# A change to a kernel

A Trainium2 kernel in raw Bass. Each change is traced through the code before it is run; then its result is given, and at the end why.

## The inputs

From the reference program:

~~~python
D_MODEL = 2048
BATCH = 1
SEQ = 256
DEPTH = 1
HEAD_DIM = 128
N_MIX_HEADS = D_MODEL // HEAD_DIM
NSA_HEADS = N_MIX_HEADS // 2
NSA_KV_GROUPS = 2
NSA_HPG = NSA_HEADS // NSA_KV_GROUPS
NSA_CMP_STRIDE = 16
NSA_CMP_LEN = 2 * NSA_CMP_STRIDE
NSA_SEL_BLOCK = 64
NSA_TOPN = 16
NSA_WINDOW = 512
NSA_FORCE_BONUS = 1.0e4
MOBA_HEADS = N_MIX_HEADS - NSA_HEADS
MOBA_BLOCK = 256
MOBA_TOPK = 3
Q_BLK = 64
MEM_LEN = 256
XA_HEADS = 4
XA_DIM = 128
PEER_HEADS = 8
PEER_NKEYS = 128
PEER_NEXPERTS = PEER_NKEYS * PEER_NKEYS
PEER_QDIM = 256
PEER_TOPK = 16
PEER_TOK_BLK = 128
DN_ALPHA = (2 * DEPTH) ** 0.25
DN_BETA = (8 * DEPTH) ** -0.25
LN_EPS = 1e-5
NSA_Q_COLS = NSA_HEADS * HEAD_DIM
NSA_KV_COLS = NSA_KV_GROUPS * HEAD_DIM
NSA_GATE_COLS = NSA_HEADS * 3
MOBA_COLS = MOBA_HEADS * HEAD_DIM
IN_SPLITS = [NSA_Q_COLS] + [NSA_KV_COLS] * 6 + [NSA_GATE_COLS] + [MOBA_COLS] * 3
IN_COLS = sum(IN_SPLITS)
kernel_name = 'nsa_moba_peer_deepnorm_hybrid'
def setup_inputs(seed: int = 0) -> dict:
    key = jax.random.key(seed)
    ks = jax.random.split(key, 24)
    nrm = lambda k, shape, s: jax.random.normal(k, shape, jnp.float32) * s
    L = DEPTH
    return {
        'x': nrm(ks[0], (BATCH, SEQ, D_MODEL), 1.0),
        'mem': nrm(ks[1], (BATCH, MEM_LEN, D_MODEL), 1.0),
        'w_in': nrm(ks[2], (L, D_MODEL, IN_COLS), D_MODEL ** -0.5),
        'cmp_pe_k': nrm(ks[3], (L, NSA_CMP_LEN, HEAD_DIM), 0.1),
        'cmp_w1_k': nrm(ks[4], (L, NSA_CMP_LEN, HEAD_DIM, HEAD_DIM), (NSA_CMP_LEN * HEAD_DIM) ** -0.5),
        'cmp_w2_k': nrm(ks[5], (L, HEAD_DIM, HEAD_DIM), HEAD_DIM ** -0.5),
        'cmp_pe_v': nrm(ks[6], (L, NSA_CMP_LEN, HEAD_DIM), 0.1),
        'cmp_w1_v': nrm(ks[7], (L, NSA_CMP_LEN, HEAD_DIM, HEAD_DIM), (NSA_CMP_LEN * HEAD_DIM) ** -0.5),
        'cmp_w2_v': nrm(ks[8], (L, HEAD_DIM, HEAD_DIM), HEAD_DIM ** -0.5),
        'w_out': nrm(ks[9], (L, NSA_Q_COLS + MOBA_COLS, D_MODEL), DN_BETA * (NSA_Q_COLS + MOBA_COLS) ** -0.5),
        'ln1_g': 1.0 + nrm(ks[10], (L, D_MODEL), 0.01),
        'ln1_b': nrm(ks[11], (L, D_MODEL), 0.01),
        'xa_wq': nrm(ks[12], (L, D_MODEL, XA_HEADS * XA_DIM), D_MODEL ** -0.5),
        'xa_wkv': nrm(ks[13], (L, D_MODEL, 2 * XA_HEADS * XA_DIM), D_MODEL ** -0.5),
        'xa_wo': nrm(ks[14], (L, XA_HEADS * XA_DIM, D_MODEL), DN_BETA * (XA_HEADS * XA_DIM) ** -0.5),
        'ln2_g': 1.0 + nrm(ks[15], (L, D_MODEL), 0.01),
        'ln2_b': nrm(ks[16], (L, D_MODEL), 0.01),
        'peer_wq': nrm(ks[17], (L, D_MODEL, PEER_HEADS * PEER_QDIM), D_MODEL ** -0.5),
        'peer_subkeys': nrm(ks[18], (L, PEER_HEADS, 2, PEER_NKEYS, PEER_QDIM // 2), (PEER_QDIM // 2) ** -0.5),
        'peer_u': nrm(ks[19], (L, PEER_NEXPERTS, D_MODEL), D_MODEL ** -0.5),
        'peer_v': nrm(ks[20], (L, PEER_NEXPERTS, D_MODEL), DN_BETA),
        'ln3_g': 1.0 + nrm(ks[21], (L, D_MODEL), 0.01),
        'ln3_b': nrm(ks[22], (L, D_MODEL), 0.01),
    }
def setup_inputs(seed=0):
    import zlib
    import numpy as np
    out = dict(_drawn_inputs(seed))
    spreads = {}
    factors = {'cmp_pe_k': 7.832, 'ln3_g': 5.529, 'ln3_b': 5.651}
    for name, (base, spread) in spreads.items():
        noise = np.random.default_rng([zlib.crc32(name.encode()), seed]).standard_normal(out[name].shape)
        drawn = base * np.exp(spread * noise) if base else spread * noise
        out[name] = __import__('jax').numpy.asarray(drawn.astype(out[name].dtype))
    for name, factor in factors.items():
        out[name] = (out[name] * factor).astype(out[name].dtype)
    return out
~~~

## The kernel

This version passes the check below. Parts that the changes do not touch are left out, as marked.

~~~python
from contextlib import ExitStack
import concourse.bass as bass
from concourse import mybir
F32 = mybir.dt.float32
F32R = mybir.dt.float32r
U32 = mybir.dt.uint32
ALU = mybir.AluOpType
ACT = mybir.ActivationFunctionType
AX_X = mybir.AxisListType.X
P = 128
T = 256
TT = T // P
D = 2048
KO = D // P
NQ = D // 512
HD = 128
NSA_H, MOBA_H, GROUPS = 8, 8, 2
CMP_STRIDE, CMP_LEN = 16, 32
N_CMP = T // CMP_STRIDE - 1
XA_H = 4
PEER_H, NKEYS, TOPK = 8, 128, 16
SCALE = float(HD) ** -0.5
ALPHA = 2.0 ** 0.25
EPS = 1e-5
MASKED = -1.0e30
TAKEN = -3.0e38
SLOPES = [2.0 ** (-(i + 1) / 2.0) for i in range(16)]
S_KC = 0
S_NQ = 8
S_GATE = 16
S_V = 17
S_MQK = 29
S_WOUT = 45
S_XK = 61
S_XV = 65
S_XQ = 69
S_XO = 73
S_PQ = 77
S_U0 = 93
CHUNKS = 128
S_V0 = S_U0 + CHUNKS
N_SLOTS = S_V0 + CHUNKS
R = 4
# ... lines 44 to 57 stand in the diff
BUFS = 3
N_NQ, N_GATE, N_MQK, N_XK, N_XQ, N_PQ, N_U = 8, 16, 17, 33, 37, 41, 57
B_KS, B_KW, B_NQ, B_MQ = 0, 2, 4, 12
A_X = 4
A_MIX = A_X + 4
A_MEM = A_MIX + 4
A_H1 = A_MEM + 8
A_XO = A_H1 + XA_H
A_H2 = A_XO + 8
W1K_AT, W1V_AT = 5, 14
W_LO, W_PAIR, W_TWICE, W_COLS = 256, 384, 448, 512
UNITS = 24
DEEP = 3
HALF = CHUNKS // 2
RU = 6
RAW = 5
RH = 3
RW = 4
GROWS_AT = (16, 28)
GROWS_AFTER = (11, 22)
KEPT = 3
ENDING = CHUNKS - KEPT
QUAD = 4
# ... lines 81 to 93 stand in the diff
def in_units(k):
    return IN_QUADS + (IN_U - IN_QUADS) * (k + 1 - QUADS_S) // (CHUNKS - QUADS_S)
def in_chunks(m):
    rest = FIRST + 2 * GATHERS - in_units(CHUNKS - 1)
    done = in_units(CHUNKS - 1) + min(rest, rest * (m + 1) // (ENDING - 4))
    if done > WGELU_ROW and m < WGELU_AT + 2:
        return WGELU_ROW
    return done
def first_token(c):
    return NU - P + sum(CLASSES[:c])
def first_set(c):
    return sum(SETS[:c])
def quads_ahead(k):
    if k < CHOICE_S:
        return 0
    return min(DENSE_Q, ((k - CHOICE_S + 1) * KO - 1) // STEPS + 1)
def chunks_ahead(n):
    return CHOICE_S + n * STEPS // KO
LAST_UNIT = (CHUNKS,) * RU + (CHOICE_S - 1,) * 3 + (20,) + (CHOICE_S - 2,) * 2
RU_ALL = len(LAST_UNIT)
RU_FRONT = 4
def u_places():
    places, uses, held = [], [0] * RU_ALL, {}
    for u in range(CHUNKS):
        open_to = [b for b in range(RU_ALL) if u <= LAST_UNIT[b]]
        free = [b for b in open_to if b not in held]
        b = free[0] if free else min(open_to, key=held.get)
        places.append((b, held.get(b), uses[b]))
        uses[b] += 1
        held[b] = u
    return places, uses
U_PLACES, U_USES = u_places()
def v_places():
    places, uses, held = [], U_USES[:RAW] + [0] * len(GROWS_AT), {}
    for u, (b, _, _) in enumerate(U_PLACES):
        if b < RAW:
            held[b] = u - CHUNKS
    for c in range(CHUNKS):
        grown = [RAW + i for i, at in enumerate(GROWS_AT) if c >= at]
# ... lines 133 to 139 left out
class Steps:
    def __init__(self, eng, sem):
        self.eng, self.sem, self.n = eng, sem, 0
    def done(self, ins):
        ins.then_inc(self.sem, 1)
# ... lines 145 to 147 left out
def build(nc, a):
    with ExitStack() as ctx:
        def sb(name, shape, dt=F32, c=ctx):
            return c.enter_context(nc.sbuf_tensor(name, shape, dt))
        def sem(name):
            return ctx.enter_context(nc.semaphore(name))
        bank = [ctx.enter_context(nc.psum_tensor(f"bank{i}", [P, 512], F32)) for i in range(8)]
        with ExitStack() as c0:
            ring_raw = sb("ring_raw", [P, R, 2048], c=c0)
            ring_hi = sb("ring_hi", [P, R, 2048], F32R, c0)
            ring_lo = sb("ring_lo", [P, R, 2048], F32R, c0)
            act_split = sb("act_split", [P, KO, 2, T], F32R, c0)
        with ExitStack() as c0:
            slots = sb("slots", [P, RU, 2048], c=c0)
            w_front = sb("w_front", [P, HALF, ND], c=c0)
            rows = sb("rows", [P, BUFS, D], c=c0)
            hrow = sb("hrow", [P, D], c=c0)
        with ExitStack() as c0:
            sb("below_extra", [P, RU + 2, 2048], c=c0)
            front_slots = sb("front_slots", [P, RU_FRONT, 2048], c=c0)
        with ExitStack() as c0:
            low_slots = sb("low_slots", [P, RAW, 2048], F32R, c0)
            high_b = sb("high_b", [P, 2048], F32R, c0)
            with ExitStack() as c2:
                grown = sb("grown", [P, len(GROWS_AT), 2048], c=c2)
            low_grown = sb("low_grown", [P, len(GROWS_AT), 2048], F32R, c0)
            hend = sb("hend", [P, TT, D], c=c0)
            gb3 = sb("gb3", [P, 2, D], c=c0)
        sb("below_ident", [P, 4 * R * 2048])
        ident = sb("ident", [P, P])
        stats = sb("stats", [P, TT, NQ, 6])
        mv2 = sb("mv2", [P, TT, 2])
        rstd = sb("rstd", [P, TT])
        sb("fill", [P, 74])
        with ExitStack() as c0:
            act_raw = sb("act_raw", [P, KO, T], c=c0)
        with ExitStack() as c0:
            CW = T + 16
            cmpT = sb("cmpT", [P, 4, CW], F32, c0)
            hidT = sb("hidT", [P, 2, 32], F32, c0)
            pe_raw = sb("pe_raw", [P, 2, CMP_LEN], F32, c0)
            w2 = sb("w2", [P, 2, P], F32, c0)
            quarters = sb("quarters", [P, 2, P], F32, c0)
            join = sb("join", [P, 32], F32, c0)
        with ExitStack() as c0:
            heads = sb("heads", [P, KO, T], c=c0)
        with ExitStack() as c0:
            oh1 = sb("oh1", [P, HOTS, QUAD, P], c=c0)
            oh2 = sb("oh2", [P, HOTS, QUAD, P], c=c0)
            idxT = sb("idxT", [P, 3, T], c=c0)
            spread_w = sb("spread_w", [P, len(CLASSES), P], c=c0)
        with ExitStack() as c0:
            w_split = sb("w_split", [P, RW, W_COLS], F32R, c0)
            high_a = sb("high_a", [P, 2048], F32R, c0)
        with ExitStack() as c0:
            spill_slots = sb("spill_slots", [P, 2, 2048], c=c0)
        hres = sb("hres", [P, TT, D])
        with ExitStack() as c1:
            with ExitStack() as c2:
                sb("below_w1", [P, 12, T], c=c2)
                w1 = sb("w1", [P, 2, 2048], c=c2)
            qkT = sb("qkT", [P, 28, T], c=c1)
            vN = sb("vN", [P, TT, 1536], c=c1)
            dist = sb("dist", [P, 384], c=c1)
            distc = sb("distc", [P, TT, NSA_H, 16], c=c1)
            maskc = sb("maskc", [P, TT, NSA_H, 16], c=c1)
            pT = sb("pT", [P, 2, 384], c=c1)
            zc = sb("zc", [P, TT, NSA_H, 16], c=c1)
            pc = sb("pc", [P, TT, NSA_H, 16], c=c1)
            pcT = sb("pcT", [P, T], c=c1)
            vcm = sb("vcm", [P, NSA_H, P], c=c1)
            kcT = sb("kcT", [P, 32], c=c1)
            gates = sb("gates", [P, TT, NSA_H, 3], c=c1)
            mc = sb("mc", [P, TT, NSA_H], c=c1)
            dc = sb("dc", [P, TT, NSA_H], c=c1)
            nm = sb("nm", [P, DEEP, 2], c=c1)
            rs = sb("rs", [P, DEEP, 2], c=c1)
            rr = sb("rr", [P, DEEP, 2], c=c1)
            with ExitStack() as c2:
                blocks = sb("blocks", [P, CMP_LEN, 32], c=c2)
            with ExitStack() as c2:
                hid_m = sb("hid_m", [P, NSA_H, P], F32, c2)
            with ExitStack() as c2:
                z = sb("z", [P, DEEP, 384], c=c2)
            gateT = pcT
        with ExitStack() as c1:
            mem_raw = sb("mem_raw", [P, KO, T], c=c1)
            with ExitStack() as c2:
                pq_first = sb("pq_first", [P, 2, 2048], F32R, c2)
            with ExitStack() as c2:
                pq = sb("pq", [P, 16, T], c=c2)
                sv = sb("sv", [P, 16, TOPK], c=c2)
                si = sb("si", [P, 16, TOPK], U32, c2)
                sif = sb("sif", [P, 16, TOPK], F32, c2)
                tv = sb("tv", [P, TT, PEER_H, TOPK], c=c2)
                tj = sb("tj", [P, PEER_H, TOPK], U32, c2)
                tji = sb("tji", [P, 2, PEER_H, TOPK], U32, c2)
                tjf = sb("tjf", [P, 2, PEER_H, TOPK], F32, c2)
                tjs = sb("tjs", [P, 2, PEER_H, TOPK], F32, c2)
                pick = sb("pick", [P, TT, 3, PEER_H, TOPK], c=c2)
                eixf = sb("eixf", [P, PAIRS], c=c2)
                eix = sb("eix", [P, PAIRS], U32, c2)
                gsum = sb("gsum", [P, TT, PEER_H], c=c2)
                subk = sb("subk", [P, 16, P], c=c2)
                sc = sb("sc", [P, 16, P], c=c2)
            xk = sb("xk", [P, XA_H, T], c=c1)
            xv = sb("xv", [P, TT, 512], c=c1)
            xq = sb("xq", [P, XA_H, T], c=c1)
            xp = sb("xp", [P, XA_H, 512], c=c1)
            xpT = sb("xpT", [P, 2, 512], c=c1)
            xm = sb("xm", [P, XA_H, 2], c=c1)
            xr = sb("xr", [P, XA_H, 2], c=c1)
            gb = sb("gb", [P, 2, D], c=c1)
        with ExitStack() as c2:
            sb("below_cross", [P, 15008], c=c2)
            bcross = sb("bcross", [P, 2, T], c=c2)
        with ExitStack() as c2:
            high_c = sb("high_c", [P, 2048], F32R, c2)
        h2T = sb("h2T", [P, KO, NU])
        iota_row = sb("iota_row", [P, P])
        eidx = sb("eidx", [P, GATHERS], U32)
        eidx_b = sb("eidx_b", [P, FIRST], U32)
        bpair = sb("bpair", [P, FIRST])
        gpair = sb("gpair", [P, GATHERS])
        apair = sb("apair", [P, GATHERS])
        wpair = sb("wpair", [P, GATHERS])
        fold = sb("fold", [P, NS + P])
        share = sb("share", [P, sum(PIECES)])
        take = sb("take", [P, NB])
        ga = sb("ga", [P, TEMPS, NU])
        sb("fill_back", [P, (3 * 160 + 16 * 160 + 2 * 32 - (3 * NU + 16 * NU + 2 * FIRST + sum(PIECES) + NB))])
        with ExitStack() as c2:
            accC = sb("accC", [P, D], c=c2)
        w_back = sb("w_back", [P, HALF, ND])
        actT_hi, actT_lo = act_split[:, :, 0, :], act_split[:, :, 1, :]
        SQUARES = [P, PEER_H, TOPK, TOPK]
        def weights(k):
            return (w_front if k < HALF else w_back)[:, k % HALF, :]
        def u_slot(u):
            b = U_PLACES[u][0]
            if b < RU:
                return slots[:, b, :]
            if b < RU + RU_FRONT:
                return front_slots[:, RU_FRONT - 1 - (b - RU), :]
            return spill_slots[:, b - RU - RU_FRONT, :]
        def raw_slot(c):
            b, _, n = PLACES[c]
            if b < RAW:
                return slots[:, b, :], x_part[b], n + 1
            return grown[:, b - RAW, :], grown_landed[b - RAW], n + 1
        def split(c):
            b = PLACES[c][0]
            lo = low_slots[:, b, :] if b < RAW else low_grown[:, b - RAW, :]
            return (high_a[:], high_b[:], high_c[:])[c % RH], lo
        cand = pq[:, 0:8, 0:CANDS].rearrange("p h (r c) -> p h r c", c=RUN)
        hot = pq[:, 8:16, :].rearrange("p h (i j) -> p h i j", i=TOPK)
        landed = [sem(f"landed{r}") for r in range(R)]
        first_landed = [sem(f"first_landed{r}") for r in range(2)]
        first_hi = sem("first_hi")
        first_lo = sem("first_lo")
        hi_ready = sem("hi_ready")
        lo_ready = sem("lo_ready")
        slots_done = sem("slots_done")
        w1_landed = [sem(f"w1_landed{i}") for i in range(2)]
        quarter_psum = sem("quarter_psum")
        quarter_ready = sem("quarter_ready")
        join_ready = sem("join_ready")
        hid_psum = sem("hid_psum")
        tb_out = sem("tb_out")
        block_half = sem("block_half")
        blocks_ready = sem("blocks_ready")
        gate_psum = sem("gate_psum")
        act_nb = sem("act_nb")
        dve_nb = sem("dve_nb")
        x_landed = [sem(f"x_landed{i}") for i in range(4)]
        const_landed = sem("const_landed")
        mem_landed = sem("mem_landed")
        res_landed = sem("res_landed")
# ... lines 326 to 398 left out
        hrow_landed = sem("hrow_landed")
# ... lines 400 to 402 left out
        row_landed = [sem(f"row_landed{i}") for i in range(BUFS)]
# ... lines 404 to 408 left out
        weighted_ready = sem("weighted_ready")
# ... lines 410 to 464 left out
        def _(pool):
# ... lines 466 to 483 left out
            for h in range(NSA_H):
                pool.tensor_scalar(distc[:, :, h, :], distc[:, :, h, :], SLOPES[2 * h], None, ALU.mult).then_inc(consts, 1)
            pool.wait_ge(act_lo, A_X)
            pool.dma_start(pe_raw[:], a["peT"]).then_inc(const_landed, 16)
            pool.dma_start(w2[:], a["w2"]).then_inc(const_landed, 16)
            for u in range(UNITS):
                pool.wait_ge(r_ready, u + 1)
                for t, (c0, c1) in enumerate(((0, P), (P, 384))):
                    pool.tensor_scalar(z[:, u % DEEP, c0:c1], z[:, u % DEEP, c0:c1], rr[:, u % DEEP, t:t + 1], None,
                                       ALU.mult).then_inc(p_ready, 1)
            pool.wait_ge(act_lo, A_MIX)
            pool.dma_start(hres[:], a["x"]).then_inc(res_landed, 16)
            pool.dma_start(mem_raw[:], a["memT"]).then_inc(mem_landed, 16)
            for k in range(2):
                if k:
                    pool.wait_ge(ln_ready, 8)
                for j, name in enumerate((f"ln{k + 1}_g", f"ln{k + 1}_b")):
                    pool.dma_start(gb[:, j, :], a[name].partition_broadcast(P)).then_inc(gb_landed, 16)
            pool.wait_ge(ln_ready, 16)
            pool.wait_ge(slots_done, S_PQ + 1)
            pool.dma_start(subk[:], a["subkT"]).then_inc(subk_landed, 16)
            pool.iota(iota_row[:], [[1, P]], base=0, channel_multiplier=0, allow_small_or_imprecise_dtypes=True).then_inc(consts, 1)
            pool.dma_start(hdram, hres[:]).then_inc(spilled, 16)
            pool.wait_ge(slots_done, S_U0)
            pool.wait_ge(spilled, 16)
            def class_rows(c):
                n, at = CLASSES[c], first_token(c)
                for e in range(PIECES[c]):
                    pool.dma_start(hrow[e * n:(e + 1) * n, :], hdram[at:at + n, 1, :]).then_inc(hrow_landed, 16)
            def class_indices(c):
                n, at, s = CLASSES[c], first_token(c), first_set(c)
                for e in range(PIECES[c]):
                    pool.dma_start(eidx_b[e * n:(e + 1) * n, s:s + SETS[c]],
                                   eix[at:at + n, e * SETS[c]:(e + 1) * SETS[c]]).then_inc(eidx_landed, 16)
            class_rows(0)
            pool.wait_ge(eix_ready, 1)
            class_indices(0)
            pool.wait_ge(eidx_landed, 16 * PIECES[0])
            for n in range(FIRST):
# ... lines 523 to 529 stand in the diff
                if n == 2 * BUFS:
                    pool.wait_ge(pick_ready, TT)
                    for half in range(2):
                        pool.dma_start(gpair[half * NS:(half + 1) * NS, :],
                                       pick[NS:P, 1, 2].rearrange("p h k -> p (h k)")[:, half * GATHERS:(half + 1) * GATHERS]
# ... lines 535 to 542 stand in the diff
            for n in range(FIRST, FIRST + 2 * GATHERS):
                pool.wait_ge(row_used, n - BUFS + 1)
                if n == FIRST + BUFS - 1:
                    for half in range(2):
                        pool.dma_start(hrow[half * NS:(half + 1) * NS, :], hdram[NS:P, 1, :]).then_inc(hrow_landed, 16)
                table, k = (a["peer_u"], n - FIRST) if n < FIRST + GATHERS else (a["peer_v"], n - FIRST - GATHERS)
                pool.indirect_dma_start(rows[:, n % BUFS, :], None, table,
                                        bass.IndirectOffsetOnAxis(ap=eidx[:, k:k + 1], axis=0)).then_inc(row_landed[n % BUFS], 16)
            pool.wait_ge(raw_slot(CHUNKS - 1)[1], 16 * raw_slot(CHUNKS - 1)[2])
            pool.dma_start(hend[:], hdram).then_inc(hend_landed, 16)
            for j, name in enumerate(("ln3_g", "ln3_b")):
                pool.dma_start(gb3[:, j, :], a[name].partition_broadcast(P)).then_inc(gb_landed, 16)
        @block.tensor
        def _(pe):
            PASSES = ((0, 0), (0, 1), (1, 0))
            ring = (ring_hi, ring_lo)
            act = (actT_hi, actT_lo)
            def block_slot(s, n, lap=None, fresh=None, tiles=(0, KO)):
                if tiles[0] == 0 and s > 1:
                    pe.wait_ge(lo_ready, s + 1 if lap is None else lap + (s + 1))
                for k in range(*tiles):
                    if fresh and k % 4 == 0:
                        pe.wait_ge(act_lo, fresh[k // 4])
                    if s < 2 and k % 4 == 0:
                        if k < 12:
                            pe.wait_ge(first_lo, k // 2 + s + 1)
                        else:
                            pe.wait_ge(lo_ready, s + 1)
                    hi, lo = (pq_first[:, w] if s == S_PQ else ring[w][:, s % R] for w in range(2))
                    pe.matmul(bank[n % 2][:, :], hi[:, k * P:(k + 1) * P], act_split[:, k].rearrange("p c t -> p (c t)"),
                              start=(k == 0), stop=False, skip_group_check=True)
                    last = pe.matmul(bank[n % 2][:, 0:T], lo[:, k * P:(k + 1) * P], actT_hi[:, k, :], start=False,
                                     stop=(k == KO - 1), skip_group_check=True)
                if tiles[1] == KO:
                    last.then_inc(slots_done, 1)
            def row_slot(s, q, nq, outs, fresh=None):
                r = s % R
                pe.wait_ge(lo_ready, s + 1)
                if fresh:
# ... lines 582 to 822 left out
                                     subk[:, b, :], start=True, stop=True)
                last.then_inc(key_psum, 1)
            pe.wait_ge(key_out, 4)
            pe.wait_ge(h2_ready, 8)
            def unit(k, tiles=(0, KO)):
                if tiles[0] == 0:
                    pe.wait_ge(tb_out, N_U + k - 1)
                    pe.wait_ge(x_part[U_PLACES[k][0]], 16 * (U_PLACES[k][2] + 1))
                for ko in range(*tiles):
                    last = pe.matmul(bank[(N_U + k) % 2][:, 0:NU], u_slot(k)[:, ko * P:(ko + 1) * P], h2T[:, ko, :],
                                     start=(ko == 0), stop=(ko == KO - 1))
                if tiles[1] == KO:
                    last.then_inc(u_done, 1)
            def quad(n):
                pe.wait_ge(oh1_ready, n + 1)
                pe.wait_ge(oh2_ready, n + 1)
                if n >= 4:
                    if n - 4 < DENSE_Q:
                        pe.wait_ge(quad_out, n - 3)
                    else:
                        pe.wait_ge(quad_copied, n - 3)
                for j in range(QUAD):
                    last = pe.matmul(bank[4 + n % 4][:, j * P:(j + 1) * P], oh2[:, n % HOTS, j, :], oh1[:, n % HOTS, j, :],
                                     start=True, stop=True)
                last.then_inc(g_mm, 1)
            for k in range(CHOICE_S - 1):
                unit(k)
            for t in range(TT):
                pe.wait_ge(pick_ready, t + 1)
                for c in range(3):
                    last = pe.transpose(bank[2 + t][:, c * P:(c + 1) * P], pick[:, t, c].rearrange("p h k -> p (h k)"), ident[:])
                last.then_inc(idx_psum, 1)
            unit(CHOICE_S - 1)
            for n in range(DENSE_Q):
                quad(n)
                for step in range(n * STEPS, (n + 1) * STEPS):
                    unit(CHOICE_S + step // KO, (step % KO, step % KO + 1))
            for k in range(QUADS_S, CHUNKS):
                if k == TURN_AT:
                    pe.wait_ge(weighted_ready, 1)
                    for c, n in enumerate(CLASSES):
                        at = sum(CLASSES[:c])
                        last = pe.matmul(bank[2][:, at:at + n], spread_w[:, c, :], take[:, at:at + n], start=True, stop=True)
                    last.then_inc(weights_psum, 1)
                if FINISH_AT <= k < FINISH_AT + QUADS - DENSE_Q:
                    quad(DENSE_Q + k - FINISH_AT)
                unit(k, (DENSE_Q * STEPS % KO if k == QUADS_S else 0, KO))
            def rest_products(c, j, first, final):
                hi, lo = split(c)
                cols = slice(j * 512, (j + 1) * 512)
                rest = bank[C_BANK + j]
                pe.matmul(rest[:, :], w_split[:, c % RW, W_PAIR:W_PAIR + P], hi[:, cols], start=first, stop=False,
                          skip_group_check=True)
                return pe.matmul(rest[0:NS, :], w_split[:, c % RW, P:ND], lo[:, cols], start=False, stop=final,
                                 skip_group_check=True)
            def whole_products(c, j, first, final):
                hi, lo = split(c)
                cols = slice(j * 512, (j + 1) * 512)
                whole = bank[V_BANKS[j]]
                pe.matmul(whole[:, :], w_split[:, c % RW, 0:P], hi[:, cols], start=first, stop=False, skip_group_check=True)
                pe.matmul(whole[:, :], w_split[:, c % RW, W_LO:W_LO + P], hi[:, cols], start=False, stop=False,
                          skip_group_check=True)
                return pe.matmul(whole[:, :], w_split[:, c % RW, 0:P], lo[:, cols], start=False, stop=final,
                                 skip_group_check=True)
            pe.wait_ge(idx_out, 2)
            pe.wait_ge(quad_copied, QUADS)
            for c in range(ENDING):
                pe.wait_ge(w_ready, c + 1)
                pe.wait_ge(split_lo, c + 1)
                for j in range(NQ):
                    if c == 0 and j == 2:
                        pe.wait_ge(tb_out, N_U + CHUNKS)
                    whole_products(c, j, c == 0, False)
                    last = rest_products(c, j, c == 0, False)
                last.then_inc(split_used, 1)
            def folded(j):
                pe.wait_ge(c_out, j + 1)
                cols = slice(j * 512, (j + 1) * 512)
                pe.matmul(bank[C_BANK + j][:, :], fold[:, NS:NS + P], hrow[:, cols], start=True, stop=False)
                pe.matmul(bank[C_BANK + j][:, :], fold[:, 0:P], accC[:, cols], start=False, stop=True).then_inc(back_ready, 1)
            for c in range(ENDING, CHUNKS):
                pe.wait_ge(w_ready, c + 1)
                pe.wait_ge(split_lo, c + 1)
            for j in range(NQ):
                for c in range(ENDING, CHUNKS):
                    last = rest_products(c, j, False, c == CHUNKS - 1)
                last.then_inc(rest_done, 1)
            pe.wait_ge(row_used, FIRST + 2 * GATHERS)
# ... lines 911 to 917 left out
        def _(act):
# ... lines 919 to 937 left out
            def block_cross(s, n, scale=None):
# ... lines 939 to 941 left out
                if scale is None:
                    ins = act.copy(bcross[:, n % 2, :], bank[n % 2][:, T:2 * T])
                else:
                    ins = act.mul(bcross[:, n % 2, :], bank[n % 2][:, T:2 * T], scale)
                ins.then_inc(block_half, 1)
# ... lines 947 to 1099 left out
            def turned_whole(t, q):
                n = (P, NU - P)[t]
# ... lines 1102 to 1120 left out
            def gelu(k):
# ... lines 1122 to 1124 left out
                if n:
                    if k - TEMPS >= CHOICE_S:
                        act.wait_ge(chunk_out, k - TEMPS - CHOICE_S + 1)
                    ins = act.activation(ga[:, k % TEMPS, 0:n], out[:, 0:n], ACT.Gelu_apprx_tanh)
                if n < NU:
                    ins = act.activation(weights(k)[:, n:NU], out[:, n:NU], ACT.Gelu_apprx_tanh)
                ins.then_inc(tb_out, 1)
            for k in range(CHOICE_S):
                gelu(k)
                if k == CHOICE_S - 4:
# ... lines 1135 to 1137 left out
                if k == CHOICE_S - 2:
# ... lines 1139 to 1150 left out
            act.wait_ge(eidx_landed, 16 * sum(PIECES) + 32)
# ... lines 1152 to 1171 left out
            for k in range(QUADS_S, CHUNKS):
                if k == BGELU_AT:
                    act.wait_ge(row_used, FIRST)
                    act.activation(bpair[:], bpair[:], ACT.Gelu_apprx_tanh).then_inc(bpair_gelu, 1)
                if FINISH_AT <= k < FINISH_AT + QUADS - DENSE_Q:
                    quad_copy(DENSE_Q + k - FINISH_AT)
# ... lines 1178 to 1186 left out
            act.wait_ge(chunk_out, CHUNKS - CHOICE_S)
            for m in range(CHUNKS - RH):
                w_high(m + RH)
                split_high(m + RH)
                if m == WGELU_AT:
# ... lines 1192 to 1199 left out
        def _(dve):
# ... lines 1201 to 1235 left out
            def blocks_sum(kv):
                dve.wait_ge(const_landed, 32)
                for g in range(GROUPS):
                    src = cmpT[:, 2 * kv + g, 0:CW]
                    windows = bass.AP(src.tensor, src.offset, [src.ap[0], [1, CMP_LEN], [CMP_STRIDE, 16]])
                    ins = dve.tensor_tensor(blocks[:, :, 16 * g:16 * g + 16], windows,
                                            pe_raw[:, kv, :].unsqueeze(2).broadcast_to([P, CMP_LEN, 16]), ALU.add)
                    st.done(ins)
# ... lines 1244 to 1257 left out
            for s in range(S_GATE, S_V + 5):
                low(s + AHEAD)
                if s == S_GATE:
# ... lines 1261 to 1264 left out
                    for h in range(NSA_H):
                        g = h // (NSA_H // GROUPS)
                        ins = dve.tensor_copy(hid_m[:, h, 16 * h:16 * h + N_CMP], hidT[:, 1, 16 * g:16 * g + N_CMP])
                    ins.then_inc(hidm_ready, 1)
# ... lines 1269 to 1302 left out
            def biased(u):
# ... lines 1304 to 1311 left out
                for t, (c0, c1) in enumerate(((0, P), (P, 384))):
                    ins = dve.tensor_reduce(nm[:, u % DEEP, t:t + 1], z[:, u % DEEP, c0:c1], AX_X, ALU.max, negate=True)
                ins.then_inc(nm_ready, 1)
            def normed(u):
# ... lines 1316 to 1319 left out
                ins = dve.reciprocal(rr[:, u % DEEP, :], rs[:, u % DEEP, :])
                if h < NSA_H:
                    st.done(ins)
                    st.settle()
                    ins = dve.tensor_tensor(rr[:, u % DEEP, :], rr[:, u % DEEP, :], gates[:, :, h, 1 + u % 3], ALU.mult)
                ins.then_inc(r_ready, 1)
# ... lines 1326 to 1489 left out
                if j + 2 < NQ:
                    marks.append(centred(0, j + 2, gb))
            for j in range(1, NQ):
                add_half(1, j)
            half_low(0, 0)
            half_variance(1)
            half_low(0, 1)
            marks = [centred(1, 0, gb)]
            half_low(0, 2)
            marks.append(centred(1, 1, gb))
            half_low(0, 3)
            for j in range(NQ):
                scaled(1, j, gb, marks[j], 3)
                if j + 2 < NQ:
                    marks.append(centred(1, j + 2, gb))
            for q in range(4):
                half_low(1, q)
            for b in range(1, R):
                low(S_PQ + b)
            for b in range(16):
                block_sum(N_PQ + b, pq[:, b, :])
                if b + R < 16:
                    low(S_PQ + b + R)
            def best16(n, values, top, index):
                for b in range(n):
                    st.done(dve.max(top(b, 0), values(b)))
                st.settle()
                for b in range(n):
                    st.done(dve.max_index(index(b, 0), top(b, 0), values(b)))
                for b in range(n):
                    st.done(dve.match_replace(values(b), top(b, 0), values(b), TAKEN))
                st.settle()
                for b in range(n):
                    st.done(dve.max(top(b, 1), values(b)))
                st.settle()
                for b in range(n):
                    st.done(dve.max_index(index(b, 1), top(b, 1), values(b)))
                st.settle()
            def gathered(n):
# ... lines 1529 to 1536 stand in the diff
                    dve.wait_ge(wpair_gelu, 1)
                    dve.wait_ge(gpair_landed, 32)
                    dve.tensor_tensor(wpair[:], wpair[:], gpair[:], ALU.mult).then_inc(wpair_ready, 1)
                    dve.wait_ge(wpair_ready, 1)
                    dve.wait_ge(row_used, FIRST + GATHERS)
                dve.wait_ge(row_landed[b], 16 * (n // BUFS + 1))
                if n < FIRST + GATHERS:
                    to = bpair[:, n:n + 1] if n < FIRST else apair[:, k:k + 1]
                    ins = dve.scalar_tensor_tensor(out=rows[:, b, :], in0=rows[:, b, :], scalar=1.0, in1=hrow[:], op0=ALU.mult,
                                                   op1=ALU.mult, accum_out=to)
                elif n == FIRST + GATHERS:
                    ins = dve.tensor_scalar(hrow[:], rows[:, b, :], wpair[:, k:k + 1], None, ALU.mult)
                else:
                    dve.wait_ge(row_used, n)
                    ins = dve.scalar_tensor_tensor(out=hrow[:], in0=rows[:, b, :], scalar=wpair[:, k:k + 1], in1=hrow[:],
                                                   op0=ALU.mult, op1=ALU.add)
                ins.then_inc(row_used, 1)
            seen = 0
            def gathers(upto):
                nonlocal seen
                while seen < min(upto, FIRST + 2 * GATHERS):
                    gathered(seen)
                    seen += 1
            for t in (1, 0):
                dve.wait_ge(key_psum, 2)
                dve.wait_ge(key_out, 4)
                best16(16, lambda b: bank[4 + b // 4][:, (b % 4) * P:(b % 4 + 1) * P] if t else sc[:, b, :],
                       lambda b, i: sv[:, b, 8 * i:8 * i + 8], lambda b, i: si[:, b, 8 * i:8 * i + 8])
                if t == 0:
                    gathers(1)
                st.done(dve.tensor_copy(sif[:], si[:]))
                halves = sv[:].rearrange("p (h c) k -> p h c k", c=2)
                fronts, backs = halves[:, :, 0, :], halves[:, :, 1, :]
                top, most = TOPK // RUN, [P, PEER_H, RUN - 1, RUN]
                st.done(dve.tensor_tensor(cand[:, :, 0:top, :].rearrange("p h r c -> p h (r c)"), backs,
                                          fronts[:, :, 0:1].broadcast_to([P, PEER_H, TOPK]), ALU.add))
                st.done(dve.tensor_tensor(cand[:, :, top:RUNS - 1, :], fronts[:, :, 1:RUN].unsqueeze(3).broadcast_to(most),
                                          backs[:, :, 0:RUN].unsqueeze(2).broadcast_to(most), ALU.add))
                st.done(dve.tensor_tensor(cand[:, :, RUNS - 1, :], fronts[:, :, RUN:TOPK],
# ... lines 1576 to 1632 left out
            for c, n in enumerate(CLASSES):
                e, at = sum(PIECES[:c]), sum(CLASSES[:c])
                st.done(dve.tensor_reduce(share[:, e:e + PIECES[c]], ident[:].rearrange("p (e b) -> p e b", b=n), AX_X, ALU.add))
                st.done(dve.tensor_reduce(take[:, at:at + n], ident[:].rearrange("p (e b) -> p b e", b=n), AX_X, ALU.add))
            gathers(IN_CHOICE)
            dve.wait_ge(idx_out, 2)
            def one_hots(n):
                if n >= HOTS:
                    dve.wait_ge(g_mm, n - HOTS + 1)
                for j in range(QUAD):
                    tok = n * QUAD + j
                    ins = dve.tensor_scalar(oh1[:, n % HOTS, j, :], iota_row[:], idxT[:, 0, tok:tok + 1], idxT[:, 2, tok:tok + 1],
                                            ALU.is_equal, ALU.mult)
                ins.then_inc(oh1_ready, 1)
                dve.tensor_tensor(oh2[:, n % HOTS], iota_row[:].unsqueeze(1).broadcast_to([P, QUAD, P]),
                                  idxT[:, 1, n * QUAD:(n + 1) * QUAD].unsqueeze(2).broadcast_to([P, QUAD, P]),
                                  ALU.is_equal).then_inc(oh2_ready, 1)
            def quad_gates(n):
                dve.wait_ge(quad_copied, n + 1)
                dve.wait_ge(tb_out, N_U + chunks_ahead(n))
                w = w_front[:, 0:chunks_ahead(n), n * QUAD:(n + 1) * QUAD]
                dve.tensor_tensor(w, bank[4 + n % 4][:].rearrange("p (t k) -> p k t", t=QUAD)[:, 0:chunks_ahead(n), :], w,
                                  ALU.mult).then_inc(quad_out, 1)
            def chunk_gates(k):
                n = QUAD * quads_ahead(k)
                dve.wait_ge(tb_out, N_U + k + 1)
                dve.tensor_tensor(weights(k)[:, 0:n], ga[:, k % TEMPS, 0:n], weights(k)[:, 0:n], ALU.mult).then_inc(chunk_out, 1)
            for n in range(DENSE_Q):
                one_hots(n)
                if n:
                    quad_gates(n - 1)
                if n >= 2:
                    for k in range(chunks_ahead(n - 2), chunks_ahead(n - 1)):
                        chunk_gates(k)
                gathers(in_quads(n))
            quad_gates(DENSE_Q - 1)
            def split_low(m):
                hi, lo = split(m)
                dve.wait_ge(split_hi, m + 1)
                dve.tensor_tensor(lo, raw_slot(m)[0], hi.bitcast(F32), ALU.subtract).then_inc(split_lo, 1)
            def w_low(c):
                dve.wait_ge(w_hi, c + 1)
                w = w_split[:, c % RW, :]
                dve.tensor_tensor(w[:, W_LO:W_LO + ND], weights(c), w[:, 0:ND].bitcast(F32), ALU.subtract).then_inc(w_ready, 1)
            def finishing(n):
                if n == 0:
                    dve.wait_ge(weights_psum, 1)
                    dve.tensor_tensor(idxT[:, 2, NU:ND], idxT[:, 2, NU:ND], bank[2][:, 0:NB], ALU.mult).then_inc(finished_ready, 1)
                    dve.wait_ge(finished_ready, 1)
                one_hots(DENSE_Q + n)
            late = chunks_ahead(DENSE_Q - 2)
            for k in range(QUADS_S, CHUNKS):
                if k == BGELU_AT + 1:
                    st.settle()
                    dve.wait_ge(bpair_gelu, 1)
                    for c in range(len(CLASSES)):
                        e, s, shape = sum(PIECES[:c]), first_set(c), [P, PIECES[c], SETS[c]]
                        ins = dve.tensor_tensor(spread_w[:, c, :].rearrange("p (e f) -> p e f", e=PIECES[c]),
                                                share[:, e:e + PIECES[c]].unsqueeze(2).broadcast_to(shape),
                                                bpair[:, s:s + SETS[c]].unsqueeze(1).broadcast_to(shape), ALU.mult)
                    ins.then_inc(weighted_ready, 1)
                if FINISH_AT - 1 <= k < FINISH_AT - 1 + QUADS - DENSE_Q:
                    finishing(k - (FINISH_AT - 1))
                while late < k:
                    chunk_gates(late)
                    late += 1
                gathers(in_units(k))
                if k == CHUNKS - 3:
                    dve.wait_ge(quad_copied, QUADS)
                    for c in range(RH):
                        w_low(c)
            split_low(0)
            chunk_gates(CHUNKS - 1)
            for m in range(1, RH):
                split_low(m)
            for m in range(CHUNKS - RH):
                w_low(m + RH)
                split_low(m + RH)
                gathers(in_chunks(m))
            def last_norm(t, turn):
                dve.wait_ge(gb_landed, 96)
                marks = [centred(t, j, gb3, hend) for j in range(2)]
                for j in range(NQ):
                    scaled(t, j, gb3, marks[j], turn, hend)
                    if j + 2 < NQ:
                        marks.append(centred(t, j + 2, gb3, hend))
            def add_whole(j):
                dve.wait_ge(v_bank, j + 1)
                h = hend[:, 0, j * 512:(j + 1) * 512]
                dve.scalar_tensor_tensor(out=h, in0=h, scalar=ALPHA, in1=bank[V_BANKS[j]][:, :], op0=ALU.mult,
                                         op1=ALU.add).then_inc(whole_out, 1)
                dve.wait_ge(whole_out, j + 1)
                st.done(dve.bn_stats(stats[:, 0, j, :], h))
            dve.wait_ge(hend_landed, 16)
            for j in range(NQ):
                add_folded(j)
            half_variance(1)
            for j in range(2):
                add_whole(j)
            last_norm(1, 4)
# ... lines 1733 to 1804 left out
~~~

## The check

Each version is built for the chip and then run in the instruction-level simulator with its race detector on. The run must end, and the outputs must be finite and agree with the reference within bounds. A version can fail by a data race, a semaphore race, a deadlock, NaN or inf, wrong values, a read of memory that it has not written, or a refusal by the build. The simulator fills memory that was never written with NaN and refuses most reads of bytes that still belong to an earlier tile.

## Change 1, to the kernel above

~~~diff
--- before.py
+++ after.py
@@ -44,14 +44,14 @@
 AHEAD = R - 1
 ND = 192
 NS = T - ND
-NU = 144
+NU = 136
 NB = ND - NU
 PAIRS = PEER_H * TOPK
 RUN = 8
 RUNS = TOPK // RUN + RUN
 CANDS = RUNS * RUN
 GATHERS = PAIRS * NS // P
-CLASSES = (32, 16)
+CLASSES = (32, 16, 8)
 SETS = [PAIRS * tokens // P for tokens in CLASSES]
 FIRST = sum(SETS)
 PIECES = [P // tokens for tokens in CLASSES]
@@ -81,13 +81,13 @@
 HOTS = 3
 DENSE_Q = NU // QUAD
 QUADS = ND // QUAD
-CHOICE_S = 27
+CHOICE_S = 28
 STEPS = 12
 QUADS_S = CHOICE_S + DENSE_Q * STEPS // KO
 TEMPS = 3
-BGELU_AT, TURN_AT, FINISH_AT = 88, 91, 94
-WGELU_AT = 44
-IN_CHOICE, IN_QUADS, IN_U = 4, 28, 76
+BGELU_AT, TURN_AT, FINISH_AT = 94, 97, 99
+WGELU_AT = 48
+IN_CHOICE, IN_QUADS, IN_U = 4, 32, 78
 WGELU_ROW = FIRST + GATHERS
 def in_quads(n):
     return IN_CHOICE + (IN_QUADS - IN_CHOICE) * (n + 1) // DENSE_Q
@@ -523,7 +523,8 @@
                 if n >= BUFS:
                     pool.wait_ge(row_used, n - BUFS + 1)
                 if n == BUFS:
-                    class_indices(1)
+                    for c in range(1, len(CLASSES)):
+                        class_indices(c)
                     for half in range(2):
                         pool.dma_start(eidx[half * NS:(half + 1) * NS, :],
                                        eix[NS:P, half * GATHERS:(half + 1) * GATHERS]).then_inc(eidx_landed, 16)
@@ -535,8 +536,9 @@
                                        ).then_inc(gpair_landed, 16)
                 if n == SETS[0]:
                     pool.wait_ge(eidx_landed, 16 * sum(PIECES) + 32)
-                if n == SETS[0] + BUFS - 1:
-                    class_rows(1)
+                for c in range(1, len(CLASSES)):
+                    if n == first_set(c) + BUFS - 1:
+                        class_rows(c)
                 pool.indirect_dma_start(rows[:, n % BUFS, :], None, a["peer_u"],
                                         bass.IndirectOffsetOnAxis(ap=eidx_b[:, n:n + 1], axis=0)).then_inc(row_landed[n % BUFS], 16)
             pool.wait_ge(eidx_landed, 16 * sum(PIECES) + 32)
@@ -1529,8 +1531,9 @@
                 b, k = n % BUFS, (n - FIRST) % GATHERS
                 if n == 0:
                     dve.wait_ge(hrow_landed, 16 * PIECES[0])
-                if n == SETS[0]:
-                    dve.wait_ge(hrow_landed, 16 * sum(PIECES))
+                for c in range(1, len(CLASSES)):
+                    if n == first_set(c):
+                        dve.wait_ge(hrow_landed, 16 * sum(PIECES[:c + 1]))
                 if n == FIRST:
                     dve.wait_ge(hrow_landed, 16 * sum(PIECES) + 32)
                 if n == FIRST + GATHERS:
~~~

### Trace

1. The diff, in order.
 - Hunk 1: `NU` 144→136, so `NB` is 56. `CLASSES` gains 8, so `SETS` = (32,16,8), `FIRST` = 56 and `PIECES` = (4,8,16), sum 28. This resizes `h2T`, `eidx_b`, `bpair`, `share`, `take`, `ga`, `fill_back` and `spread_w`.
 - Hunk 2: `CHOICE_S` is 28; the marks become 94, 97, 99 and 48; `IN_QUADS` 32, `IN_U` 78. `DENSE_Q` is 34.
 - Hunk 3: pool calls `class_indices(1)` and `class_indices(2)` at n = 3 (`eidx_b`, `eidx_landed`).
 - Hunk 4: `class_rows(c)` at n = `first_set(c) + BUFS - 1` (`hrow`, `hrow_landed`).
 - Hunk 5: DVE waits on `hrow_landed` at each class start.

2. Token ranges. `first_token` gives 8, 40, 56, and 56+8 = 64 = `NS`, where the `NS:P` gathers begin. The classes cover tile-1 rows 8..63, with no gap.

3. Do the `hrow` waits hold? Class 1: pool n = 34 waits `row_used` ≥ 32 and then issues 8 DMAs. DVE at n = 32 waits 16*12 = 192. Class 2: pool n = 50 waits `row_used` ≥ 48 and issues 16 DMAs. DVE at n = 48 waits 448. Class 2's increments are issued only after DVE has used row 47, so they cannot satisfy the 192 wait. The `FIRST` wait is 480, with the issue at n = 58 after `row_used` ≥ 56. The old contents of `hrow` are consumed each time, and no wait is circular.

4. Indices. Class 0 waits 64. The 8+16+2 further DMAs give 448+32 = 480, awaited at n = 32, before `eidx_b` column 32 is used. The class 2 destination is partitions 8e..8e+7, columns 48..55, the source `eix[56:64, 8e:8e+8]`. Shapes match.

5. Dense quads. 34*12 = 408 steps, so `QUADS_S` = 28+25 = 53 with remainder 8. The dense loop runs unit 53 over tiles 0..7 and the later loop calls `unit(53, (8, 16))`, so the accumulation is complete. `chunks_ahead(33)` = 52 and `quads_ahead(52)` = min(34, 399//12+1) = 34. `quads_ahead(51)` = 32, and `chunks_ahead(31)` = 51, `chunks_ahead(32)` = 52: the two functions agree. DVE's dense loop ends at chunk 51 and `late` starts at 52. The act body for these quads is left out.

6. Slots with the later `CHOICE_S`. Spill slots serve units up to 26, which precede the `pick` transposes and `idx_psum` on the PE. Front slots serve units up to 27, before `quad(0)`; front slot 0 ends at unit 20, and column 16384 is first reached by gelu 21 (12288+21*192 = 16320). Those limits hold.

7. Can `bpair_gelu` deadlock? `in_units(92)` = 32+46*40//75 = 56, so DVE issues the last class gather at k = 92. Act at k = 94 awaits `row_used` ≥ 56, and DVE awaits `bpair_gelu` only at k = 95. PE awaits `weighted_ready` at 97, DVE awaits `weights_psum` at 98, and PE's `quad(34)` comes at 99. Each wait has a producer ahead of it. The last `quad(47)` is at k = 112, before the k = 125 wait.

8. The class algebra. For b = 8, `share` gets 16 columns (p//8 == e) and `take` gets 8 (p%8 == b). `spread_w[:, 2]` is viewed as [P,16,8], with `bpair[:, 48:56]`. The three matmuls write columns 0:32, 32:48 and 48:56 of `bank[2]`. Each is a single-matmul group, so a later start clears only written bits and not data, as the Trainium skill's PSUM page states. Those results stand.

9. Space at the back. 3104 − (19*136 + 112 + 28 + 56 = 2780) = 324, so `fill_back` is positive and the tail's end is unchanged. `h2T` to the end is 3104+128+64+192+192+12288 = 15968 columns, the same as before.

10. Where does the larger `spread_w` lie? The overlay stacks release their bytes on exit. `below_ident` is 32768 columns, and `ident`, `stats`, `mv2`, `rstd` and `fill` add 128+48+4+2+74 = 256, so the base is 33024 when only declared columns are counted, alignment gaps aside. The overlay from that base is `oh1` 3*4*128 = 1536, `oh2` 1536, `idxT` 768, then `spread_w`. Before the change `spread_w` was 256, total 4096, ending at 37120, exactly the size of `hres`. Now `spread_w` is 384, total 4224. `spread_w[:, 2, :]` occupies columns 37120..37247, past `hres`.

11. What owns those columns at k = 95? `hres` [P, 2, 2048] ends at 37120. Both `c1` stacks and the `below_cross` and `high_c` stacks have been closed by the line `h2T = sb("h2T", [P, KO, NU])`, so `h2T` starts at 37120. `mem_raw` also lies there but is from an earlier phase. Hence `spread_w[:, 2, 0:128]` is the same memory as `h2T[:, 0, 0:128]`, the ko = 0 moving operand of tokens 0..127.

12. Is `h2T` dead by then? No: `pe.matmul(..., u_slot(k)[...], h2T[:, ko, :], ...)` runs for every unit up to 127, while DVE writes `spread_w` in `k == BGELU_AT + 1`, k = 95.

13. Does anything order the write with PE's reads? Before k = 95 DVE has waited `tb_out` ≥ `N_U` + 94 (gelu 93, thus unit 93) through `chunk_gates(93)`. `bpair_gelu` comes from act at k = 94, printed ahead of the later work of that pass. PE's `unit(95)` waits only `tb_out` ≥ `N_U` + 94 and `unit(96)` waits `N_U` + 95. Neither waits for DVE's write, and DVE does not wait for them. The first PE wait on it is `weighted_ready` at 97. So the ko = 0 reads of units 95 and 96 are unordered with the write of class 2.

14. Later effects. Units 97..127 read the overwritten ko = 0 columns after the semaphore, so their activations are wrong as well. `high_c` also shares the start of `h2T`; its first split is in left-out act lines and is not needed for the finding.

15. Weighing. The class, index and quad arithmetic closes. The overlay overflow by 128 columns into live `h2T` does not. The race between DVE's third `spread_w` write and PE's unit reads is met at k = 95, ahead of the output comparison that wrong values would need. Forecast: the race detector reports it. Forecast: the race detector reports it; wrong values would be second.

Verdict before the run: it fails with a data race (chance of passing: 4 in 100).

### Result

The version failed with a data race.

~~~text
RaceCondition: Single-core race (core 0)
WRITE(spread_w) without proper synchronization with prior op READ(h2T) which is PE instruction #4798, but this WRITE is only synchronized with PE instructions through #4765.
Prior Instruction I-7141 :  PE Matmult wait:S[x_part1]>=240 out=[dt.float32@bank1_set:[[512, 128], [1, 136]]] in=[dt.float32@h2T_set:[[2176, 128], [1, 136]], dt.float32@slots_set+2048:[[12288, 128], [1, 128]]] start_tensor_calc=True stop_tensor_calc=False tile_size=(128, 128) tile_position=(0, 0) 
Current Instruction I-14500 : DVE TensorTensor out=[dt.float32@spread_w_set+256:[[384, 128], [1, 128]]] in=[dt.float32@share_set+12:[[28, 128], [1, 16], [0, 8]], dt.float32@bpair_set+48:[[56, 128], [0, 16], [1, 8]]] op=AluOpType.mult  update:S[weighted_ready]++1
~~~

## Trying a fix

Steps 10 to 13 found it: `spread_w_set+256` is class 2, written over `h2T`. PE read #4798, into bank1 with `start_tensor_calc=True`, fits `unit(96)`, while DVE is synchronized only through #4765. The third 128 columns need bytes outside live `h2T`; `fill_back` has 324 spare.

~~~diff
--- before.py
+++ after.py
@@ -196,5 +196,5 @@
             oh2 = sb("oh2", [P, HOTS, QUAD, P], c=c0)
             idxT = sb("idxT", [P, 3, T], c=c0)
-            spread_w = sb("spread_w", [P, len(CLASSES), P], c=c0)
+            spread_w = sb("spread_w", [P, len(CLASSES) - 1, P], c=c0)
         with ExitStack() as c0:
             w_split = sb("w_split", [P, RW, W_COLS], F32R, c0)
@@ -276,5 +276,6 @@
         take = sb("take", [P, NB])
         ga = sb("ga", [P, TEMPS, NU])
-        sb("fill_back", [P, (3 * 160 + 16 * 160 + 2 * 32 - (3 * NU + 16 * NU + 2 * FIRST + sum(PIECES) + NB))])
+        spread_end = sb("spread_end", [P, P])
+        sb("fill_back", [P, (3 * 160 + 16 * 160 + 2 * 32 - (3 * NU + 16 * NU + 2 * FIRST + sum(PIECES) + NB + P))])
         with ExitStack() as c2:
             accC = sb("accC", [P, D], c=c2)
@@ -284,4 +285,6 @@
         def weights(k):
             return (w_front if k < HALF else w_back)[:, k % HALF, :]
+        def class_spread_w(c):
+            return spread_w[:, c, :] if c < len(CLASSES) - 1 else spread_end[:]
         def u_slot(u):
             b = U_PLACES[u][0]
@@ -865,5 +868,5 @@
                     for c, n in enumerate(CLASSES):
                         at = sum(CLASSES[:c])
-                        last = pe.matmul(bank[2][:, at:at + n], spread_w[:, c, :], take[:, at:at + n], start=True, stop=True)
+                        last = pe.matmul(bank[2][:, at:at + n], class_spread_w(c), take[:, at:at + n], start=True, stop=True)
                     last.then_inc(weights_psum, 1)
                 if FINISH_AT <= k < FINISH_AT + QUADS - DENSE_Q:
@@ -1691,5 +1694,5 @@
                     for c in range(len(CLASSES)):
                         e, s, shape = sum(PIECES[:c]), first_set(c), [P, PIECES[c], SETS[c]]
-                        ins = dve.tensor_tensor(spread_w[:, c, :].rearrange("p (e f) -> p e f", e=PIECES[c]),
+                        ins = dve.tensor_tensor(class_spread_w(c).rearrange("p (e f) -> p e f", e=PIECES[c]),
                                                 share[:, e:e + PIECES[c]].unsqueeze(2).broadcast_to(shape),
                                                 bpair[:, s:s + SETS[c]].unsqueeze(1).broadcast_to(shape), ALU.mult)
~~~

`spread_w` returns to 256 columns, so its overlay ends at 37120, where `h2T` starts. `spread_end` takes 128 of the 324 spare columns; `fill_back` keeps 196 and `w_back` does not move. The bytes of `spread_end` belonged only to earlier phases such as `mem_raw` and `w1`. The write and the matmul keep `weighted_ready` between them. The main risk is a second fault hidden by the race, likely in left-out act lines tied to the new marks. Chance of passing: 86 in 100.

The patched version passed the check.

The pass confirms that the third class only needed bytes of its own; the patched version was not run on a chip. The patch cures the fault: the DVE write and the PE read both go to `spread_end`, and no wait is added. It gives up 128 columns of `fill_back` and no part of the change. The second fault that the forecast feared, a guess at left-out act lines, did not show.

## Why change 1 failed

The code's allocation order decides which tensors share bytes. Shared SBUF columns may be written by a compute instruction only when what they hold is no longer needed and the last accesses to them by other compute instructions and DMAs are ordered ahead of the write, by a wait or an explicit drain, directly or through a chain. Before the change the size protected these lines. Two classes took 256 columns, which ended the overlay at 37120, exactly where `hres` ends.

A chip would be harmed as well: units 97 to 127 read the overwritten operand even when the race falls kindly.

The trace in hindsight. The forecast was right. Steps 10 to 13 decided it. Step 13 is incomplete: it lists units 95 and 96, but with DVE synchronized only through unit 93, unit 94 is unordered too. The gap of 33 between the two PE numbers agrees: the 16 matmuls of unit 94, the 16 of unit 95 and the first of unit 96. Step 13 also says that the units wait only on `tb_out`, while `unit` waits on `x_part` as well, as the message shows; that wait comes before the read and does not order the read ahead of DVE's write. The result settles the overlay address and the missing order. Step 5 left the act body of the quads open, and step 14 set aside the left-out act lines of `high_c`; the pass of the patched version answers both for the simulator only. The wrong values of step 14 were not run to an output.

To carry over. When a change lengthens a list that sizes a buffer in a hand-laid overlay, add up the overlay's columns against the region it shares, and check whether the tensor beyond it is still in use, or its last accesses are not ordered ahead, when the new tail is written.
